# A change to a kernel

A Trainium2 kernel in raw Bass. Each change is traced through the code before it is run; then its result is given, and at the end why.

## The inputs

From the reference program:

~~~python
D_MODEL = 1024
BATCH = 1
SEQ = 256
DEPTH = 2
CHUNK = 64
HEAD_DIM = 64
SWA_HEADS = 8
SWA_KV_HEADS = 2
SWA_GROUP = SWA_HEADS // SWA_KV_HEADS
SWA_WINDOW = 128
SWA_WIN_CHUNKS = (SWA_WINDOW + CHUNK - 1) // CHUNK
RWKV_HEADS = 4
RWKV_W_RANK = 64
RWKV_A_RANK = 64
RWKV_G_RANK = 128
RWKV_GN_EPS = 64e-5
FOX_HEADS = 4
FOX_BLOCK = 128
DSA_HEADS = 4
IDX_HEADS = 4
IDX_DIM = 64
DSA_TOPK_MAX = 256
DSA_BLOCK = 128
D_FF = 2816
N_EXPERTS = 8
TOP_K = 2
D_FF_EXPERT = 1408
N_DENSE = (DEPTH + 1) // 2
N_MOE = DEPTH // 2
N_BRANCHES = 4
DN_ALPHA = (2 * DEPTH) ** 0.25
DN_BETA = (8 * DEPTH) ** -0.25
LN_EPS = 1e-5
ATTN_SCALE = HEAD_DIM ** -0.5
IDX_SCALE = IDX_DIM ** -0.5
IDX_W_SCALE = IDX_HEADS ** -0.5
SWA_Q = SWA_HEADS * HEAD_DIM
SWA_KV = SWA_KV_HEADS * HEAD_DIM
RWKV_W = RWKV_HEADS * HEAD_DIM
FOX_W = FOX_HEADS * HEAD_DIM
DSA_W = DSA_HEADS * HEAD_DIM
MIX_WIDTHS = (SWA_Q, RWKV_W, FOX_W, DSA_W)
MIX_WIDTH = SWA_Q + RWKV_W + FOX_W + DSA_W
D_IN = sum(IN_GROUPS)
def setup_inputs(seed=0):
    out = dict(first_inputs(seed))
    for name, value in second_inputs(seed + 1).items():
        if name != "x":
            out[name + "_2"] = value
    return out
def setup_inputs(seed=0):
    import zlib
    import numpy as np
    out = dict(_drawn_inputs(seed))
    spreads = {}
    factors = {'swa_sinks': 8.0,
     'rwkv_w_up': 8.0,
     'rwkv_a0': 7.995,
     'rwkv_k_k': 8.0,
     'rwkv_k_a': 3.975,
     'rwkv_gn_g': 4.98,
     'rwkv_gn_b': 7.933,
     'gate_bias': 3.769,
     'router_b': 4.769,
     'b_mod_2': 2.89,
     'norm_mix_2': 8.0,
     'moba_q_norm_2': 8.0,
     'moba_k_norm_2': 8.0,
     'moba_out_norm_2': 8.0,
     'diff_q_norm_2': 8.0,
     'diff_k_norm_2': 8.0,
     'diff_lambda_2': 4.545,
     'diff_subln_2': 8.0,
     'norm_ffn_2': 7.114}
    for name, (base, spread) in spreads.items():
        noise = np.random.default_rng([zlib.crc32(name.encode()), seed]).standard_normal(out[name].shape)
        drawn = base * np.exp(spread * noise) if base else spread * noise
        out[name] = __import__('jax').numpy.asarray(drawn.astype(out[name].dtype))
    for name, factor in factors.items():
        out[name] = (out[name] * factor).astype(out[name].dtype)
    return out
~~~

## The kernel

This version passes the check below. Parts that the changes do not touch are left out, as marked.

~~~python
from contextlib import ExitStack, contextmanager
import math
import numpy as np
import concourse.bass as bass
from concourse import mybir
F32 = mybir.dt.float32
U32 = mybir.dt.uint32
I32 = mybir.dt.int32
ALU = mybir.AluOpType
ACT = mybir.ActivationFunctionType
AX = mybir.AxisListType.X
P = 128
# ... lines 13 to 95 left out
        before = dict(self.count)
# ... lines 97 to 108 left out
def build(nc, a, out, known):
    with ExitStack() as ctx:
        S = Signals(nc, ctx, known)
# ... lines 112 to 145 left out
        psum = ctx.enter_context(nc.psum_tensor("psum", [P, 8, 512], F32))
# ... lines 147 to 207 left out
        number, before = view(WIDE), view(P)
# ... lines 209 to 378 left out
        def _(sp):
# ... lines 380 to 396 left out
            for seg, l in segments:
# ... lines 398 to 400 left out
                elif seg == "moe":
# ... lines 402 to 426 left out
                    del order[:]
# ... lines 428 to 550 left out
        def _(act):
# ... lines 552 to 854 left out
                act.wait_ge(*ready("pe_job", "xt", which, l, t, 1))
                for k in range(4, KT):
                    step(act.activation(xT[:, k, t * P:t * P + P], psum[:, 3, (k - 4) * P:(k - 4) * P + P],
                                        ACT.Identity, scale=modcol[:, l, 8 + 24 * i + k:9 + 24 * i + k],
                                        bias=modcol[:, l, 24 * i + k:24 * i + k + 1]), "modulated", which, l, t, k)
            def keep_rows(l):
                for i in range(2):
                    act.wait_ge(*ready("pe_job", "spread", l, i))
                    step(act.copy(grow[:, i, :], psum[:, 4 + 2 * i:6 + 2 * i, :].rearrange("p b f -> p (b f)")),
                         "grow", l, i)
            def square_heads(l, n):
                i = ORDER2[n]
                act.wait_ge(*ready("pe_job", "in2", l, i))
                q = QK.index(i)
                if q >= 2:
                    act.wait_ge(*ready("dve", "headsum", l, QK[q - 2]))
                step(act.activation(tsq[:, q % 2, :], psum[:, n % 2, :], ACT.Square, scale=HD ** -0.5), "sq", l, i)
            def head_roots(l, n):
                i = ORDER2[n]
                b = QK.index(i) % 2
                act.wait_ge(*ready("dve", "headsum", l, i))
                step(act.activation(ri8[:, b], ss8[:, b], ACT.Ln, bias=eps[:, 2:3]), "headlog", l, i)
                act.wait_ge(*ready("act", "headlog", l, i))
                step(act.activation(ri8[:, b], ri8[:, b], ACT.Exp, scale=-0.5), "headroot", l, i)
            def keep_heads(l, n):
                i = ORDER2[n]
                q = HEADS2.index(i)
                act.wait_ge(*ready("pe_job", "qt", l, i))
                step(act.activation(qT[:, 2 * q:2 * q + 2, :], psum[:, 2, :].rearrange("p (a b) -> p a b", a=2),
                                    ACT.Copy, scale=prm(l, ("moba_q", "moba_k", "diff_q", "diff_k")[q // 2])),
                     "qt", l, i)
            def keep_values(l, n):
                i = ORDER2[n]
                v0 = 256 * V2.index(i)
                act.wait_ge(*ready("pe_job", "in2", l, i))
                step(act.copy(vtm[:, :, v0:v0 + 256], psum[:, n % 2, :].rearrange("p (t b) -> p t b", t=2)),
                     "values", l, i)
            def exp2(l, p):
                act.wait_ge(*ready("dve", "nm2", l, p))
                if p >= 4:
                    act.wait_ge(*ready("dve", "om", l, p - 4))
                for qt, (k0, nk) in enumerate(KEYS):
                    for h in range(2):
                        s = Sm2[:, p % 4, h, k0:k0 + nk]
                        step(act.activation(s, s, ACT.Exp, bias=nm[:, p % 2, qt, h:h + 1],
                                            accum_out=den4[:, p % 4, qt, h:h + 1]), "exp2", l, p)
            def keep_probs(l, p):
                act.wait_ge(*ready("pe_job", "pt2", l, p))
                if p >= 2:
                    act.wait_ge(*ready("pe_job", "o2", l, p - 2))
                nh = 2 if p < 4 else 1
                step(act.copy(PT2[:, p % 2, 0:nh, :], psum[:, 6:6 + nh, 0:PACK]), "pt2", l, p)
            def square_outs(l, p):
                act.wait_ge(*ready("pe_job", "o2", l, p))
                if p >= 2:
                    act.wait_ge(*ready("dve", "outsum", l, p - 2))
                step(act.activation(usq[:, p % 2, :], psum[:, 3, 256 * (p % 2):256 * (p % 2) + 256], ACT.Square),
                     "usq", l, p)
            def out_roots(l, p):
                m, d = (4, HD) if p < 4 else (2, P)
                act.wait_ge(*ready("dve", "outsum", l, p))
                step(act.activation(ro4[:, p % 2, 0:m], os4[:, p % 2, 0:m], ACT.Ln, scale=1.0 / d), "outlog", l, p)
                act.wait_ge(*ready("act", "outlog", l, p))
                step(act.activation(ro4[:, p % 2, 0:m], ro4[:, p % 2, 0:m], ACT.Exp, scale=-0.5), "outroot", l, p)
            def keep_outs(l, p):
                act.wait_ge(*ready("pe_job", "ot2", l, p))
                step(act.activation(oT8[:, p, :], psum[:, 2, 0:SEQ], ACT.Copy,
                                    scale=prm(l, "moba_out" if p < 4 else "diff_sub")), "oT2", l, p)
            for l in range(DEPTH):
                if l == 0:
                    warm_roots("ln2", 1)
                    norm_root(0, "ln2", 1)
                    row_sum("mix", l, 0)
                    norm_root(1, "ln2", 1)
                    modulate("mix", l, 0)
                    row_sum("mix", l, 1)
                else:
                    warm_roots("mix", l)
                    row_sum("mix", l, 0)
                    modulate("mix", l, 0)
# ... lines 935 to 941 stand in the diff
                    act.wait_ge(*ready("pool", "tables", 0))
                square_heads(l, 0)
# ... lines 944 to 949 stand in the diff
                head_roots(l, 3)
                keep_heads(l, 1)
                square_heads(l, 4)
                head_roots(l, 4)
                keep_heads(l, 3)
                exp2(l, 0)
                keep_heads(l, 4)
                keep_values(l, 5)
                keep_probs(l, 0)
                exp2(l, 1)
                square_heads(l, 6)
                head_roots(l, 6)
                square_outs(l, 0)
                keep_probs(l, 1)
                out_roots(l, 0)
                exp2(l, 2)
# ... lines 966 to 974 stand in the diff
                keep_heads(l, 7)
                keep_outs(l, 1)
                square_outs(l, 2)
                keep_probs(l, 3)
                out_roots(l, 2)
                square_heads(l, 9)
                head_roots(l, 9)
                keep_outs(l, 2)
                square_outs(l, 3)
                exp2(l, 4)
                out_roots(l, 3)
                square_heads(l, 10)
                keep_heads(l, 9)
                keep_probs(l, 4)
                head_roots(l, 10)
                keep_outs(l, 3)
                exp2(l, 5)
                keep_values(l, 11)
                keep_heads(l, 10)
                square_outs(l, 4)
                keep_probs(l, 5)
                out_roots(l, 4)
                keep_outs(l, 4)
                square_outs(l, 5)
                exp2(l, 6)
                out_roots(l, 5)
                keep_probs(l, 6)
                keep_outs(l, 5)
                exp2(l, 7)
                keep_probs(l, 7)
                square_outs(l, 6)
                out_roots(l, 6)
                keep_outs(l, 6)
                square_outs(l, 7)
                out_roots(l, 7)
                keep_outs(l, 7)
                warm_roots("ffn", l)
                row_sum("ffn", l, 0)
                modulate("ffn", l, 0)
                row_sum("ffn", l, 1)
                modulate("ffn", l, 1)
                feed_forward("ffn2", l)
        @block.tensor
        def _(pe):
            barrier = barrier_of(pe)
            take = slot_of()
            def job(ins, *key):
                ins.then_inc(*made("pe_job", *key))
            def unit(*key):
                slot = take()
                pe.wait_ge(*ready("slot%d" % slot, "unit", *key))
                return ring[:, slot, :]
            def used(*key):
                S.also("pe_job", "unit", *key)
            def keep_clock(bank, n):
                for _ in range(n):
                    pe.matmul(psum[:, bank, 0:P], ident[:], ident[:], start=True, stop=True)
            def turn(src, tag, t, made_by=None):
                if made_by is not None:
                    pe.wait_ge(*ready("dve", *made_by, t))
                for k in range(KT):
                    ins = pe.transpose(psum[:, 2 * t + k // 4, (k % 4) * P:(k % 4) * P + P],
                                       src[:, t, k * P:k * P + P], ident[:])
                    if k % 4 == 3:
                        job(ins, "xt", *tag, t, k // 4)
            def turn_scaled(which, l, t):
                pe.wait_ge(*ready("dve", "diag", which, l, t))
                if which == "mix" and t == 1:
                    pe.wait_ge(*ready("dve", "mod_ready", l))
                for k in range(KT):
                    ins = pe.matmul(psum[:, 2 + k // 4, (k % 4) * P:(k % 4) * P + P],
                                    x[:, t, k * P:k * P + P], diag[:, t, :], start=True, stop=True)
                    if k % 4 == 3:
                        job(ins, "xt", which, l, t, k // 4)
            def copied(tag, t):
                def wait(k):
                    if k % 4 == 0:
                        pe.wait_ge(*ready("act", "xt", *tag, t, k // 4))
                return range(KT), wait
            def modulated(which, l, t):
                def wait(k):
                    pe.wait_ge(*ready("dve" if k < 4 else "act", "modulated", which, l, t, k))
                return (0, 4, 1, 5, 2, 6, 3, 7), wait
            def arrived(order, wait, n):
                for k in order:
                    if n == 0:
                        wait(k)
# ... lines 1062 to 1074 left out
            def spread(l):
                pe.wait_ge(*ready("pool", "g_diag", l))
                if l == 0:
                    keep_clock(3, 6)
# ... lines 1079 to 1192 left out
            def experts():
                pe.wait_ge(*ready("pool", "numbers"))
                keep_clock(0, 8)
# ... lines 1196 to 1203 left out
                keep_clock(0, 18)
# ... lines 1205 to 1423 left out
            def project(l, n):
                i = ORDER2[n]
                if n >= 2:
                    old = ORDER2[n - 2]
                    pe.wait_ge(*(ready("act", "values", l, old) if old in V2 else ready("dve", "normed", l, old)))
                w = unit("in2", l, i)
                for t in range(NT):
                    ins = token_tile(psum[:, n % 2, t * 256:t * 256 + 256], w, 0, 256, t)
                job(ins, "in2", l, i)
                used("in2", l, i)
            def turn_heads(l, n):
# ... lines 1435 to 1437 left out
                if turned_last:
                    pe.wait_ge(*ready("act", *turned_last[0]))
# ... lines 1440 to 1444 left out
                turned_last[:] = [("qt", l, i)]
            def turn_outs(l, p):
                pe.wait_ge(*ready("dve", "om", l, p))
                pe.wait_ge(*ready("act", *turned_last[0]))
                for t in range(NT):
                    ins = pe.transpose(psum[:, 2, t * P:t * P + P], om[:, p, t, :], ident[:])
                job(ins, "ot2", l, p)
                turned_last[:] = [("oT2", l, p)]
            turned_last = []
            def scores2(l, p):
                q, k = (qT[:, p, :], qT[:, 4 + p, :]) if p < 4 else (qT[:, 4 + p, :], qT[:, 8 + p, :])
                pe.wait_ge(*ready("act", "qt", l, (2, 2, 3, 3, 8, 8, 9, 9)[p]))
                if p >= 1:
                    pe.wait_ge(*ready("dve", "sm2", l, p - 1))
                else:
                    pe.wait_ge(*ready("act", "grow", l, 1))
                for h in range(2):
                    for qt, (k0, nk) in enumerate(KEYS):
                        ins = pe.matmul(psum[:, 4 + h, k0:k0 + nk], q[hb(h), qt * P:qt * P + P], k[hb(h), 0:nk],
                                        start=True, stop=True)
                job(ins, "s2", l, p)
            def turn_probs2(l, p):
                pe.wait_ge(*(ready("act", "exp2", l, p) if p < 4 else ready("dve", "p2", l, p)))
                if p >= 1:
                    pe.wait_ge(*ready("act", "pt2", l, p - 1))
                for h in range(2 if p < 4 else 1):
                    for o in range(0, PACK, P):
                        ins = pe.transpose(psum[:, 6 + h, o:o + P], Sm2[:, p % 4, h, o:o + P], ident[:])
                job(ins, "pt2", l, p)
            def weigh2(l, p):
                pe.wait_ge(*ready("act", "pt2", l, p))
                pe.wait_ge(*ready("act", "values", l, V2[p // 2]))
                if p >= 2:
                    pe.wait_ge(*ready("dve", "om", l, p - 2))
                for qt, (k0, nk) in enumerate(KEYS):
                    for h in range(2 if p < 4 else 1):
                        n = HD if p < 4 else P
                        o = 256 * (p % 2) + qt * P + h * HD
                        for k in range(qt + 1):
                            ins = pe.matmul(psum[:, 3, o:o + n], PT2[:, p % 2, h, k0 + k * P:k0 + k * P + P],
                                            vtm[:, k, P * p + h * HD:P * p + h * HD + n],
                                            start=(k == 0), stop=(k == qt))
                job(ins, "o2", l, p)
# ... lines 1488 to 1508 left out
            for l in range(DEPTH):
                if l == 0:
                    pe.wait_ge(*ready("pool", "ident"))
                    keep_clock(7, 6)
# ... lines 1513 to 1547 left out
                if l == 1:
                    keep_clock(7, 14)
# ... lines 1550 to 1657 left out
                        job(ins, "Znew", l, c)
                    if c >= 1:
                        pe.wait_ge(*ready("act", "y", l, c - 1))
                    for h in range(4):
                        ct, r_ = h // 2, hb(h)
                        m, dst = 2 * c + ct, psum[r_, 2, ct * CH:ct * CH + CH]
                        if c > 0:
                            pe.matmul(dst, Z[r_, z, ct, :], KR[r_, ct, c, 1, :], start=True, stop=False)
                        pe.matmul(dst, SA[r_, c % 2, ct, :], AB[r_, m, 1, :], start=(c == 0), stop=False)
                        ins = pe.matmul(dst, tokV[r_, m, :], GR[r_, m, 1, :], start=False, stop=True)
                    job(ins, "Y", l, c)
                pe.wait_ge(*ready("act", "y", l, NC - 1))
                ins = pe.matmul(psum[:, 4, :], block_ones[:], yv[:], start=True, stop=True)
                job(ins, "mean", l)
                pe.wait_ge(*ready("dve", "y_sq", l))
                ins = pe.matmul(psum[:, 5, :], block_ones[:], sq[:], start=True, stop=True)
                job(ins, "var", l)
                fill(l, G[9], (6,))
                barrier()
                fill_in.clear()
                for t in range(NT):
                    ins = pe.transpose(psum[0:4, 2, t * P:t * P + P], forget[:, t, :], ident[:])
                job(ins, "forget", l)
                for qt in range(NT):
                    nk = P * (qt + 1)
                    for h2 in range(2):
                        for h in range(2):
                            ins = pe.matmul(psum[:, 6 - 2 * qt + h, h2 * 256:h2 * 256 + nk],
                                            dsa_qi[hb(h), h2, qt * P:qt * P + P], dsa_ki[hb(h), 0:nk],
                                            start=True, stop=True)
                    job(ins, "idx", l, qt)
                fill(l, in_attention(l), (0, 1))
                for b in (0, 1):
                    if b in fill_in:
                        pe.wait_ge(*ready("act", "filled", l, fill_in[b]))
                attention(l)
                barrier()
                fill_in.clear()
                fill(l, G[8], (0, 1))
                pe.wait_ge(*ready("wb", l))
                for c in range(KT):
                    if c >= 2:
                        pe.wait_ge(*ready("dve", "prod", l, c - 2))
                    for b in range(4):
                        rows_of = (range(0, 4), range(4, 6), range(6, 8), range(8, 10))[b]
                        dst = psum[:, 4 + 2 * (c % 2) + b // 2, (b % 2) * 256:(b % 2) * 256 + 256]
                        for k in rows_of:
                            ins = pe.matmul(dst, (wb_first[:, k] if k < 7 else wb_last[:, k - 7])[:, c * P:c * P + P], oT[:, k, :],
                                            start=(k == rows_of[0]), stop=(k == rows_of[-1]))
                    job(ins, "branch", l, c)
                out_rows(l)
                def normalised(t):
                    turn(x, ("f1", l), t, ("ln", "ln1", l))
                    return copied(("f1", l), t)
                if l == 0:
                    dense(("ffn1", 0), normalised)
                else:
                    for t in range(NT):
                        if t == 1:
                            keep_clock(7, 5)
                        order, wait = normalised(t)
                        for k in arrived(order, wait, 0):
                            ins = pe.matmul(psum[:, 4 + t, 0:N_EXP], xT[:, k, t * P:t * P + P], router[:, k, :],
                                            start=(k == 0), stop=(k == KT - 1))
                        job(ins, "router", t)
                    pe.wait_ge(*ready("dve", "router_logits", NT - 1))
                    experts()
            for l in range(DEPTH):
                if l == 0:
                    spread(0)
                else:
                    turn_mod(1, 1)
                first = []
                for t in range(NT):
                    turn_scaled("mix", l, t)
                    order, wait = modulated("mix", l, t)
                    for n in range(2):
                        if t == 0:
                            first.append(unit("in2", l, ORDER2[n]))
                        ins = token_tile(psum[:, n, t * 256:t * 256 + 256], first[n], 0, 256, t, arrived(order, wait, n))
# ... lines 1738 to 1748 stand in the diff
                project(l, 4)
                turn_heads(l, 3)
                scores2(l, 0)
                project(l, 5)
                turn_heads(l, 4)
                turn_probs2(l, 0)
                scores2(l, 1)
                project(l, 6)
                weigh2(l, 0)
                turn_probs2(l, 1)
# ... lines 1759 to 1772 stand in the diff
                weigh2(l, 3)
                scores2(l, 4)
                project(l, 10)
                turn_heads(l, 9)
                turn_probs2(l, 4)
                turn_outs(l, 3)
                scores2(l, 5)
                project(l, 11)
                turn_heads(l, 10)
                weigh2(l, 4)
                turn_probs2(l, 5)
                join(l, 0, 0)
                join(l, 0, 1)
                scores2(l, 6)
                turn_outs(l, 4)
                weigh2(l, 5)
                join(l, 0, 2)
                join(l, 0, 3)
                scores2(l, 7)
                turn_probs2(l, 6)
                turn_outs(l, 5)
                join(l, 0, 4)
                join(l, 0, 5)
                join(l, 1, 0)
                turn_probs2(l, 7)
                weigh2(l, 6)
                join(l, 1, 1)
                join(l, 1, 2)
                turn_outs(l, 6)
                weigh2(l, 7)
                join(l, 1, 3)
                join(l, 0, 6)
                turn_outs(l, 7)
                join(l, 1, 4)
                join(l, 0, 7)
                join(l, 1, 5)
                join(l, 1, 6)
                join(l, 1, 7)
                def gated(t):
                    turn_scaled("ffn", l, t)
                    return modulated("ffn", l, t)
                dense(("ffn2", l), gated)
        @block.vector
        def _(dve):
            barrier = barrier_of(dve)
            def step(ins, *key):
                ins.then_inc(*made("dve", *key))
                dve.wait_ge(S.sem("dve"), S.count["dve"])
            def xstep(ins, *key):
                ins.then_inc(*made("x_dve", *key))
                value = S.count["x_dve"] + S.credit("x_dve")
                dve.wait_ge(S.sem("x_dve"), S.turn * (known.per_turn["x_dve"] if known else 1) + value)
            def free(ins, *key):
                ins.then_inc(*made("dve", *key))
            def two(v):
                return v.rearrange("p (a b) -> p a b", a=2)
            def norm_sums(src, t, *key):
                for h in range(2):
                    free(dve.bn_stats(stat[:, t, h, :], src[:, t, h * 512:h * 512 + 512]))
                dve.wait_ge(S.sem("dve"), S.count["dve"])
                norm_sum(t, *key)
            def norm_sum(t, *key):
                step(dve.bn_aggr(mv[:, t, :], stat[:, t, :, :].rearrange("p h s -> p (h s)")), "var", *key, t)
            def norm_rows(src, t, *key):
                centred(src, t, *key)
                norm_scaled(t, *key)
            def centred(src, t, *key):
                dve.wait_ge(*ready("act", "sd", *key, t))
                step(dve.reciprocal(rs[:, t:t + 1], sd[:, t:t + 1]))
                step(dve.scalar_tensor_tensor(out=x[:, t, :], in0=src[:, t, :], scalar=mv[:, t, 0:1],
                                              in1=rows[:, 0, :], op0=ALU.subtract, op1=ALU.mult))
            def norm_scaled(t, *key):
                step(dve.scalar_tensor_tensor(out=x[:, t, :], in0=x[:, t, :], scalar=rs[:, t:t + 1],
                                              in1=rows[:, 1, :], op0=ALU.mult, op1=ALU.add), "ln", *key, t)
            def mod_columns(l, bank):
                dve.wait_ge(*ready("pe_job", "mod_columns", l))
                step(dve.tensor_tensor(modcol[:, l, :], psum[:, bank, 0:48], prm(l, "b_mod", 0, 48), ALU.add))
                for i, name in enumerate(("norm_mix", "norm_ffn")):
                    sc = modcol[:, l, 8 + 24 * i:16 + 24 * i]
                    step(dve.scalar_tensor_tensor(out=sc, in0=sc, scalar=1.0, in1=prm(l, name, 0, 8), op0=ALU.add,
                                                  op1=ALU.mult), "mod_ready", l)
# ... lines 1854 to 2498 left out
~~~

## The check

Each version is built for the chip and then run in the instruction-level simulator with its race detector on. The run must end, and the outputs must be finite and agree with the reference within bounds. A version can fail by a data race, a semaphore race, a deadlock, NaN or inf, wrong values, a read of memory that it has not written, or a refusal by the build. The simulator fills memory that was never written with NaN and refuses most reads of bytes that still belong to an earlier tile.

## Change 1, to the kernel above

~~~diff
--- before.py
+++ after.py
@@ -935,7 +935,8 @@
                     row_sum("mix", l, 1)
                 modulate("mix", l, 1)
                 act.preload_act_table_set("natural_log_exp_and_others")
-                keep_rows(l)
+                if l == 0:
+                    keep_rows(l)
                 act.wait_ge(*ready("dve", "lam_sums", l))
                 step(act.activation(lam[:, 2:4], lam[:, 0:2], ACT.Exp), "lam", l)
                 if l == 0:
@@ -944,6 +945,8 @@
                 head_roots(l, 0)
                 square_heads(l, 1)
                 head_roots(l, 1)
+                if l == 1:
+                    keep_rows(l)
                 keep_heads(l, 0)
                 keep_values(l, 2)
                 square_heads(l, 3)
@@ -966,9 +969,9 @@
                 square_heads(l, 7)
                 head_roots(l, 7)
                 keep_heads(l, 6)
-                keep_outs(l, 0)
                 square_outs(l, 1)
                 keep_probs(l, 2)
+                keep_outs(l, 0)
                 out_roots(l, 1)
                 exp2(l, 3)
                 keep_values(l, 8)
@@ -1738,11 +1741,12 @@
                         if t == 1:
                             job(ins, "in2", l, ORDER2[n])
                             used("in2", l, ORDER2[n])
+                del turned_last[:]
+                if l == 1:
+                    keep_clock(3, 6)
+                project(l, 2)
                 if l == 1:
                     spread(1)
-                    keep_clock(3, 14)
-                del turned_last[:]
-                project(l, 2)
                 turn_heads(l, 0)
                 project(l, 3)
                 turn_heads(l, 1)
@@ -1759,14 +1763,14 @@
                 scores2(l, 2)
                 project(l, 7)
                 turn_heads(l, 6)
-                turn_outs(l, 0)
                 weigh2(l, 1)
                 turn_probs2(l, 2)
                 scores2(l, 3)
+                turn_outs(l, 0)
                 project(l, 8)
                 turn_heads(l, 7)
+                weigh2(l, 2)
                 turn_outs(l, 1)
-                weigh2(l, 2)
                 turn_probs2(l, 3)
                 project(l, 9)
                 turn_outs(l, 2)
~~~

### Trace

1. Hunks in order.
 - ACT 1: `keep_rows(l)` stays early only for l=0 (reads banks 4–7, writes `grow`).
 - ACT 2: for l=1 it runs after `head_roots(l, 1)`.
 - ACT 3: `keep_outs(l, 0)` (bank 2 to `oT8`) moves behind `square_outs(l, 1)` and `keep_probs(l, 2)`.
 - PE 1: for l=1 `spread(1)` follows `project(l, 2)`, and `keep_clock(3, 14)` becomes `keep_clock(3, 6)` ahead of it. `del turned_last[:]` moves up.
 - PE 2: `turn_outs(l, 0)` moves from before `weigh2(l, 1)` to after `scores2(l, 3)`; `weigh2(l, 2)` now precedes `turn_outs(l, 1)`. Banks 2, 3 and 4–7 are touched.

2. Does `keep_clock(3, 6)` overwrite live data? It writes bank 3, columns 0:128. ACT's `modulate` last reads bank 3 for k=4..7. The t=1 token tiles with n=0 wait for every k through `pe.wait_ge(*ready("dve" if k < 4 else "act", "modulated", ...))`, so those reads are over.

3. Can the later spread cycle with ACT? PE: `project(1, 2)` waits for `normed` of `ORDER2[0]`, which needs ACT's `headroot` for n=0. ACT issues that before `keep_rows(1)`. `head_roots(l, 1)` needs `in2` for n=1, issued before `project(1, 2)`. `keep_heads(l, 0)` follows `keep_rows(1)`, and PE's `turn_heads(l, 0)` follows `spread(1)`. No printed cycle. The DVE consumers of `grow` are left out.

4. Do scores overwrite spread's banks? `scores2(l, 0)` writes banks 4 and 5 after `ready("act", "grow", l, 1)`. `turn_probs2(l, 0)` writes banks 6 and 7 later on the same queue. `keep_rows` has read all four by then; closed.

5. Is bank 2 still handed over one user at a time? The new order is heads 6, outs 0, heads 7, outs 1, outs 2. `turned_last` is `("qt", l, 6th)`, then `("oT2", l, 0)`, then qt of n=7, then `("oT2", l, 1)`. `turn_outs` waits on `turned_last[0]`, and `turn_heads` does too when it is non-empty. Clearing it before `project(l, 2)` is harmless, since project does not use it.

6. Deadlock around outs 0? ACT: heads 6, `square_outs(1)` needs `o2` 1, `keep_probs(2)` needs `pt2` 2, `keep_outs(0)` needs `ot2` 0. PE issues weigh 1, probs 2, scores 3, outs 0 in that order. `scores2(l, 3)` waits for `sm2` 2; `exp2(l, 2)`, which waits for `nm2` 2, is ahead on ACT. `turn_outs(l, 0)` needs `om` 0, for which `out_roots(l, 0)` is already issued. Then `out_roots(l, 1)`, `exp2(l, 3)`, `keep_heads(l, 7)` and outs 1 can follow. No cycle is visible.

7. Bank 3: `weigh2` writes columns from `256 * (p % 2)`, guarded only by `ready("dve", "om", l, p - 2)`. For p=1 that is no `om` wait at all. Byte overlap: p=1 uses 256:512 and p=0 uses 0:256, which are disjoint; p=2 waits for `om` 0. Bytes are safe.

8. Bank level: can another engine still read bank 3 then? The Trainium skill's PSUM page says a TensorE write and a VectorE or ScalarE access to one bank and quadrant collide even at disjoint columns. Before the change `turn_outs(l, 0)` preceded `weigh2(l, 1)`, and its `pe.wait_ge(*ready("dve", "om", l, p))` put `om` 0 first. Every other printed `weigh2(p)` also follows `turn_outs(p-1)`: 3 after 2, 4 after 3, up to 7 after 6.

9. ACT's read first: `square_outs(l, 0)` precedes `keep_probs(l, 1)` on ACT, and `weigh2(l, 1)` waits for `pt2` 1; ScalarE's queue is strict FIFO, and `square_outs(1)` stands likewise before `pt2` 2. ACT's side closes.

10. DVE's read: the reuse guard on `om` marks `om` as the reader that frees a half. For p=2, `om` 1 should follow `out_roots(l, 1)`, which ACT issues after `keep_probs(l, 2)` and `keep_outs(l, 0)`. PE's waits before `weigh2(l, 2)` are `normed` 6, `normed` 7, `oT2` 0, `pt2` 2, values and `om` 0. None names `om` 1. Only a DVE order with `om` 1 before `normed` 7 would close it; that DVE code is left out. ACT produces `headroot` 7 well before `outroot` 1, which points the other way. For p=1 the same question hangs on `om` 0 against `normed` 6, and `headroot` 6 also comes before `outroot` 0.

11. Weighing: the spread move and the bank 2 reordering look sound. The two `weigh2` calls lose the only printed wait that kept PE off bank 3 while DVE reads the other half. The forecast is a PSUM bank conflict, met first at `weigh2(l, 1)` or `weigh2(l, 2)` of layer 0. Doubt remains over the unseen DVE order, and the p-2 guard shows the halves were laid out for overlap.

Verdict before the run: it fails with a data race (chance of passing: 45 in 100).

### Result

The version failed with a data race.

~~~text
PsumBankConflict: PSUM bank conflict (core 0): DVE READ(psum) and the earlier PE WRITE(psum) both use PSUM bank 3, partitions 0-31, and nothing orders them: the earlier instruction is PE instruction #6281 and engine DVE is only synchronized with PE instructions through #6257.
Prior Instruction I-10651 :  PE Matmult out=[dt.float32@psum_set+1920:[[4096, 128], [1, 64]]] in=[dt.float32@arena_set+16564:[[27700, 128], [1, 64]], dt.float32@arena_set+7680:[[27700, 128], [1, 128]]] start_tensor_calc=False stop_tensor_calc=True tile_size=(128, 128) tile_position=(0, 0) 
Current Instruction I-15529 : DVE TensorTensor wait:S[dve]>=918 out=[dt.float32@arena_set+17460:[[27700, 128], [1, 256]]] in=[dt.float32@psum_set+1536:[[4096, 128], [1, 256]], dt.float32@small_set+184:[[256, 128], [1, 4], [0, 64]]] op=AluOpType.mult  update:S[dve]++1
~~~

## Trying a fix

Step 10 found this. The write at psum+1920 is bank 3, column 384, written by `weigh2(l, 1)`; the DVE read at +1536 covers columns 0:256, likely the `om` 0 multiply. A repair must make each `weigh2(p)` wait for `om` p-1, which also mends `weigh2(l, 2)`.

~~~diff
--- before.py
+++ after.py
@@ -1478,6 +1478,6 @@
                 pe.wait_ge(*ready("act", "pt2", l, p))
                 pe.wait_ge(*ready("act", "values", l, V2[p // 2]))
-                if p >= 2:
-                    pe.wait_ge(*ready("dve", "om", l, p - 2))
+                if p >= 1:
+                    pe.wait_ge(*ready("dve", "om", l, p - 1))
                 for qt, (k0, nk) in enumerate(KEYS):
                     for h in range(2 if p < 4 else 1):
~~~

The wait keeps PE off bank 3 until DVE has read the other half, and no count changes. The main risk is a deadlock. `om` 0 needs nothing PE issues after `weigh2(l, 1)`. `om` 1 needs `o2` 1, `pt2` 2 and `ot2` 0 on ACT, all issued before `weigh2(l, 2)`. The p-2 reader is likely covered by DVE order. A fault in the moved spread, hidden so far, remains possible. Chance of passing: 87 in 100.

The patched version passed the check.

The run confirms that the patched version has no reported race or deadlock; the patched version was not run on a chip. The patch cures the fault by a wait, and `weigh2` can no longer overlap the read for `om` p-1. "A repair must make each `weigh2(p)` wait" is too strong: from p=3 on, `turn_outs(l, p - 1)` already waits. No reported conflict named the `weigh2(l, 2)` hazard, and "likely" for p-2 rests on left-out DVE lines. The DVE line that makes `om` is left out as well. That the reported read is the one for `om` 0 follows from its columns 0:256, its multiply by four per-head factors, and the passing run in which `om` 0 is waited for.

## Why change 1 failed

The PSUM page makes any TensorE write and VectorE read of one bank and quadrant at the same time a collision, even where the bytes are disjoint. In the passing kernel `turn_outs(l, 0)` stood ahead of `weigh2(l, 1)`, and its wait for `om` 0 held PE back. A chip would be harmed when the two overlap: `PSUM_COLLISION`, and wrong data for the reader.

The trace in hindsight. Steps 8 and 10 decided it. Step 10's list, "PE's waits before `weigh2(l, 2)` are `normed` 6, `normed` 7, `oT2` 0, `pt2` 2, values and `om` 0", has `normed` 7 where `turn_heads(l, 7)` waits for `roped` 7, and is incomplete: `scores2(l, 3)` also waits for `sm2` 2, `turn_probs2(l, 2)` for `exp2` 2, and `turn_outs(l, 0)` for the `qt` of n=6. None of these names `om` 1, so the suspicion stands.

The `normed` 7 entry, and the comparison of `om` 0 with `normed` 6, rest on `turn_heads` lines and a DVE order that are left out. The message settles the doubt for p=1. The p=2 hazard, `weigh2(l, 2)` against `om` 1, was not reported; in the patched version the wait inside `weigh2` covers it.

To carry over. When a PE block that waits on VectorE or ScalarE is moved past a matmul into a PSUM bank, check whether that wait was what kept the matmul off the bank while the other engine still accesses any part of it in the same quadrant. Disjoint columns do not protect.
